# A change to a kernel

A Trainium2 kernel in raw Bass. Each change is traced through the code before it is run; then its result is given, and at the end why.

## The inputs

From the reference program:

~~~python
D_MODEL = 1024
BATCH = 1
SEQ = 512
DEPTH = 1
HEAD_DIM = 64
N_HEADS_A = 8
N_HEADS_B = 8
N_HEADS = N_HEADS_A + N_HEADS_B
D_A = N_HEADS_A * HEAD_DIM
D_B = N_HEADS_B * HEAD_DIM
D_MIX = D_A + D_B
N_IDX_HEADS = 4
IDX_DIM = 64
TOPK_MAX = 256
DIL_PATTERNS = ((128, 1), (512, 4), (2048, 16))
BLOCK = 128
N_BUCKETS = 32
MAX_DISTANCE = 128
EPS = 1e-6
SPLITS = (D_A, D_A, D_A, D_A, N_IDX_HEADS * IDX_DIM, IDX_DIM, N_IDX_HEADS, D_B, D_B, D_B, D_B)
D_IN = sum(SPLITS)
N_HEADS_2 = 8
N_KV = 2
GROUP = N_HEADS_2 // N_KV
ROT_DIM = HEAD_DIM // 4
ROPE_THETA = 500000.0
CMP_BLOCK = 32
CMP_STRIDE = 16
CMP_HIDDEN = 4 * HEAD_DIM
SEL_BLOCK = 64
SEL_TOPK = 16
WINDOW = 512
Q_BLOCK = 128
N_NSA_BRANCHES = 3
ATTN_WIDTH = N_HEADS_2 * HEAD_DIM
KV_WIDTH = N_KV * HEAD_DIM
POOL_WIDTH = 512
POOL_WINDOWS = (2, 4, 8, 16)
POOL_GROUP = POOL_WIDTH // len(POOL_WINDOWS)
D_FF = 4 * D_MODEL
IN_WIDTH = sum(IN_SIZES)
NEG_INF = -1e30
FORCE_SCORE = 1e4
_drawn_inputs = setup_inputs
def setup_inputs(seed=0):
    out = dict(first_inputs(seed))
    for name, value in second_inputs(seed + 1).items():
        if name != "x":
            out[name + "_2"] = value
    return out
def setup_inputs(seed=0):
    import zlib
    import numpy as np
    out = dict(_drawn_inputs(seed))
    spreads = {}
    factors = {'norm_gain': 5.57,
     'rel_bias': 6.114,
     'q_norm_a': 8.0,
     'k_norm_a': 8.0,
     'q_norm_b': 8.0,
     'k_norm_b': 8.0,
     'cmp_pe_k_2': 64.0,
     'cmp_pe_v_2': 64.0,
     'norm_mix_2': 8.0,
     'cmp_k_w1_2': 8.0,
     'cmp_k_w2_2': 8.0,
     'cmp_v_w1_2': 8.0,
     'cmp_v_w2_2': 8.0,
     'w_branch_attn_2': 8.0,
     'pool_scale_2': 25.301,
     'norm_mlp_2': 37.083}
    for name, (base, spread) in spreads.items():
        noise = np.random.default_rng([zlib.crc32(name.encode()), seed]).standard_normal(out[name].shape)
        drawn = base * np.exp(spread * noise) if base else spread * noise
        out[name] = __import__('jax').numpy.asarray(drawn.astype(out[name].dtype))
    for name, factor in factors.items():
        out[name] = (out[name] * factor).astype(out[name].dtype)
    return out
~~~

## The kernel

This version passes the check below. Parts that the changes do not touch are left out, as marked.

~~~python
from contextlib import ExitStack
import numpy as np
import concourse.bass as bass
from concourse import mybir
F32 = mybir.dt.float32
F32R = mybir.dt.float32r
ALU = mybir.AluOpType
ACT = mybir.ActivationFunctionType
AX = mybir.AxisListType
P = 128
S = 512
D = 1024
NT = S // P
KC = D // P
HD = 64
NH = 8
# ... lines 17 to 29 left out
Q2, KV2, KWVG, POOL, MERGE = 0, 512, 1024, 1304, 1816
GATES = 24
G2 = 2
# ... lines 33 to 35 left out
NC = (S - CMP_BLOCK) // CMP_STRIDE + 1
NCP = NC + 1
# ... lines 38 to 41 left out
V_G1, V_G2, V_G3, V_QB, V_KB, V_QA, V_KA, V_PS, V_PEK, V_PEV, V_EPS, V_EPSQ, V_END = np.cumsum(
# ... lines 43 to 46 left out
UNIT = 1024
RAW_UNITS, HI_UNITS = 5, 4
# ... lines 49 to 72 left out
    half = N_BUCKETS // 2
# ... lines 74 to 82 left out
    def cols(a, c, n, at=0, width=512):
# ... lines 84 to 94 left out
def weight_units(w):
    w1, w2 = w["w_in"], w["w_in_2"]
# ... lines 97 to 102 left out
    def nats(a, name, c, n=512):
        return [(name, u, *rows(a, c, n, u)) for u in range(4)]
# ... lines 105 to 112 stand in the diff
    return units, branch
def build(nc, w, out):
    groups = weight_groups(w)
    number = {name: n for n, (name, _) in enumerate(groups)}
    units, branch = weight_units(w)
    unit_of = {(name, k): u for u, (name, k, _, _) in enumerate(units)}
    U2 = unit_of[("kv2", 0)]
# ... lines 120 to 141 left out
    A2 = [(g, i) for g in ("kv2", "kwvg", "q2") for i in range(NT)]
    A2 += [("pool", g) for g in range(4)]
# ... lines 144 to 151 stand in the diff
    A3 = [("ff", c) for c in range(DFF // P)]
    AT = {tile: n for n, tile in enumerate(A1 + A2 + A3)}
    BRANCH = [(0, 1), (1, 1), (0, 0), (1, 0)] + [(e, n) for e in range(2, KC) for n in (1, 0)]
    branch_last = {e: max(BRANCH.index((e, 0)), BRANCH.index((e, 1))) for e in range(KC)}
# ... lines 156 to 164 stand in the diff
    T2 += [("q2", c) for c in range(2)]
    T2 += [("kcT", 0)] + [("ec", n) for n in range(2)]
    AT_STEP = {50: 0, 54: 1, 58: 2}
# ... lines 168 to 174 stand in the diff
        def sb(name, shape):
            return ctx.enter_context(nc.sbuf_tensor(name, shape, F32))
        def sem(name):
            return ctx.enter_context(nc.semaphore(name))
        bank = [ctx.enter_context(nc.psum_tensor(f"bank{b}", [P, 512], F32)) for b in range(8)]
# ... lines 180 to 188 left out
        ARENA = 28900
        arena_at = nc.sbuf_base
        arena = sb("arena", [P, ARENA])
        used = [0]
        def region(n, at=None):
# ... lines 194 to 223 left out
        used[0] = 0
        q2 = region(NT * 512)
# ... lines 226 to 233 left out
        uT_at = used[0]
        uT = region(4 * S).rearrange("p (g s) -> p g s", g=4)
        ptmp_at = used[0]
        ptmp = [region(S) for _ in range(2)]
        ga_at = used[0]
# ... lines 239 to 242 left out
        hidk_at = used[0]
# ... lines 244 to 246 left out
        kcT = region(G2 * NCP).rearrange("p (g c) -> p g c", g=G2)
        vdiag = region(G2 * 4 * HD).rearrange("p (g n) -> p g n", g=G2)
        pmT = uT
        attn = region(NT * 512).rearrange("p (i n) -> p i n", i=NT)
# ... lines 251 to 256 stand in the diff
        ecT = dup[:, 1, :, :, :, :].rearrange("p i g r d -> p (i g r d)")
        ec_of = [ec.rearrange("p (m r c) -> p m r c", r=2, c=NCP)[:, :, n, :] for n in range(2)]
# ... lines 259 to 262 left out
        xn3 = region(2 * D, 18528 + 2 * D).rearrange("p (i n) -> p i n", i=2)
        gfin = region(D, ARENA - D)
        places = {"hT": hT_at, "wring": wring_at, "arena": arena_at}
        def half(name, n, at):
            return nc.alloc_sbuf_tensor_at(name, [P, n], F32R, offset=places[at[0]] + 4 * at[1])
        h_tmp = {"h2": [qk1[:, 1, 3, m, :] for m in (0, 3)], "h3": ptmp}
        h_hi = half("h_hi", KC * S, ("hT", 0))
        h_lo = half("h_lo", KC * S, ("wring", (RAW_UNITS + HI_UNITS) * UNIT))
        h3_lo = half("h3_lo", KC * S, ("arena", 22624))
        a_hi = half("a_hi", 4 * S, ("hT", 0))
        a_lo = half("a_lo", 4 * S, ("hT", 4 * S))
        q2T_hi = half("q2T_hi", 4 * S, ("arena", q2T_at))[:, :].rearrange("p (c s) -> p c s", c=4)
# ... lines 275 to 282 stand in the diff
        u_hi = [half(f"u_hi{n}", UNIT, ("wring", UNIT * (RAW_UNITS + n))) for n in range(HI_UNITS)]
# ... lines 284 to 345 left out
        small2_in = sem("small2_in")
        ckv_in = [sem(f"ckv_in{m}") for m in range(2)]
# ... lines 348 to 362 left out
        a_full = sem("a_full")
        a_free = sem("a_free")
        t_full = sem("t_full")
        t_free = sem("t_free")
        r_full = sem("r_full")
        r_free = sem("r_free")
# ... lines 369 to 385 left out
        side_full = sem("side_full")
        side_free = sem("side_free")
        qk2_hi_done = sem("qk2_hi_done")
        kc_hi_done = sem("kc_hi_done")
        kc_lo_done = sem("kc_lo_done")
# ... lines 391 to 393 left out
        pooled = sem("pooled")
# ... lines 395 to 412 left out
        w2o_lo_done = sem("w2o_lo_done")
# ... lines 414 to 422 stand in the diff
        w_lo_done = sem("w_lo_done")
        ff_hi_done = sem("ff_hi_done")
        ff_lo_done = sem("ff_lo_done")
        relu_done = sem("relu_done")
# ... lines 427 to 432 stand in the diff
        R_BRANCH, R_OUT2, R_FF = 2 * NT, 2 * NT + 2 * KC, 4 * NT + 2 * KC
# ... lines 434 to 454 left out
        def _(sp):
# ... lines 456 to 495 left out
            for n, (name, parts) in enumerate(groups):
# ... lines 497 to 503 left out
                if name == "wo1":
                    for u in range(U2, U2 + RAW_UNITS):
                        load_unit(u)
                    sp.wait_ge(pv_done, NS)
                    for i in range(NT):
                        sp.dma_start(x[:, i, :], w["x"][0, i * P:(i + 1) * P, :]).then_inc(x_in, 16)
                    sp.dma_start(strip0, w["consts"][:, C_STRIP:C_STRIP + S]).then_inc(strip0_in, 16)
                if name == "block2":
                    for u in range(U2 + RAW_UNITS, len(units)):
                        load_unit(u)
                        if u == U2 + 5:
                            sp.wait_ge(zeroed, 1)
# ... lines 516 to 528 stand in the diff
                    for e in range(3, KC):
                        load_branch(e)
                if name == "f1_3":
                    sp.wait_ge(xn_done, 2 * NT)
                    sp.dma_start(gfin, w["norm_final_2"].to_broadcast([P, D])).then_inc(gfin_in, 16)
            for i in range(NT):
                sp.wait_ge(y_done, i + 1)
                sp.dma_start(out[0, i * P:(i + 1) * P, :], x[:, i, :]).then_inc(out_done, 16)
            sp.wait_ge(out_done, 16 * NT)
        def unit_arrived(eng, u):
            eng.wait_ge(unit_in[u % RAW_UNITS], 16 * sum(len(units[m][3]) for m in range(u % RAW_UNITS, u + 1, RAW_UNITS)))
# ... lines 540 to 544 left out
        def _(pe):
            mm = nc.tensor.matmul
            def a_bank(tile):
                n = AT[tile]
                if n >= 2:
                    pe.wait_ge(a_free, n - 1)
                return bank[n % 2]
            def t_bank(tile):
                n = TT[tile]
                if n >= 2:
                    pe.wait_ge(t_free, n - 1)
                return bank[4 + n % 2]
            def three(b, weights, cols, act, rows, weights_first, start, stop):
                (w_high, w_low), (a_high, a_low) = weights, act
                for n, (wt, a) in enumerate(((w_high, a_high), (w_high, a_low), (w_low, a_high))):
                    lhs, rhs = wt[:, cols], a[:, rows]
                    if not weights_first:
                        lhs, rhs = rhs, lhs
                    last = mm(b, lhs, rhs, start=(start and n == 0), stop=(stop and n == 2))
                return last
            def unit(u):
                return u_hi[u % HI_UNITS], u_lo[u % RAW_UNITS]
            def nat_unit(name, k, width=512, tiles=range(NT), behind=None):
                u = unit_of[(name, k)]
                pe.wait_ge(u_lo_done, u + 1)
                for i in tiles:
                    if k == 0:
                        if name == "kb":
# ... lines 573 to 579 stand in the diff
                        last = three(bank[i][:, 0:width], unit(u), slice(c * width, (c + 1) * width), (h_hi, h_lo),
                                     slice((2 * k + c) * S + i * P, (2 * k + c) * S + (i + 1) * P), False,
                                     2 * k + c == 0, 2 * k + c == KC - 1)
                    if k == 3:
                        last.then_inc(a_full, 1)
                    elif i == tiles[-1] and NT - 1 in tiles:
                        last.then_inc(nat_used, 1)
                    if behind is not None:
                        behind(k, i)
            def t_unit(name, e, chunks=range(KC), width=P):
                u = unit_of[(name, e)]
                if chunks[0] == 0:
                    pe.wait_ge(u_lo_done, u + 1)
                    a_bank((name, e))
                for k in chunks:
                    if u == 0:
                        pe.wait_ge(h_lo_done, k + 1)
                    last = three(bank[AT[(name, e)] % 2][0:width, :], unit(u), slice(k * width, (k + 1) * width), (h_hi, h_lo),
                                 slice(k * S, (k + 1) * S), True, k == 0, k == KC - 1)
                if chunks[-1] == KC - 1:
                    last.then_inc(a_full, 1)
# ... lines 601 to 686 left out
            def mixed_transposes(o):
                pe.wait_ge(o_free, o + 1)
                b = t_bank(("mx", o))
                for i in range(NT):
                    last = nc.tensor.transpose(b[:, i * P:(i + 1) * P], qk1[:, o // 4, o % 4, OUTS, i * P:(i + 1) * P], ident)
                last.then_inc(t_full, 1)
            pe.wait_ge(t_free, TT[("qk", "qb", 3)] + 1)
            pe.wait_ge(rel_free, IDX_HEADS * (NT - 1))
            for t in range(0, NS + 4, 2):
                if t == HALF:
                    pe.wait_ge(t_free, TT[("qk", "qa", 3)] + 1)
                if t < NS:
                    if t >= 2:
                        pe.wait_ge(l_done, t)
# ... lines 701 to 721 stand in the diff
                            pe.wait_ge(r_free, r - 3)
                        for k in range(KC):
                            last = product(bank[r % 4][:, :], i, n, k)
                        last.then_inc(r_full, 1)
            h2 = lambda i: h_transposes("h2", xn2, NT, [i])
# ... lines 727 to 729 left out
            def product1(b, i, n, j):
# ... lines 731 to 733 left out
                    pe.wait_ge(mixed_lo_done, j + 1)
                return three(b, (wo_high_of(n, k)[:, 0, :], wo_low_of(n, k)[:, 0, :]), slice(0, 512),
# ... lines 736 to 748 stand in the diff
                nat_unit("q2", k)
            pe.wait_ge(a_free, AT[("kwvg", NT - 1)] + 1)
            for n in range(4):
                if n == 2:
                    pe.wait_ge(rope_done, 1)
                for g in range(G2):
                    b = t_bank(("kv", n, g)) if n < 3 else bank[6 + g]
                    for i in range(NT):
# ... lines 757 to 764 stand in the diff
                b = a_bank((("hidk", "hidv")[m], 0))
                for c in range(2):
                    for j in range(16):
                        last = mm(b[:, 64 * c:64 * c + G2 * NC], ckv[name][:, j, c * P:(c + 1) * P],
                                  blk[m][:, :, :, j].rearrange("p g c -> p (g c)"), start=(j == 0), stop=(j == 15))
                last.then_inc(a_full, 1)
# ... lines 771 to 792 left out
            last.then_inc(a_full, 1)
            for e in range(4, 8):
                if e == 7:
                    pe.wait_ge(kcn_done, 1)
                    b = t_bank(("kcT", 0))
                    for g in range(G2):
                        last = nc.tensor.transpose(b[:, g * NCP:g * NCP + NC], kcn[0:NC, g, :, :].rearrange("p r d -> p (r d)"),
# ... lines 800 to 805 stand in the diff
            for i in range(NT):
                for m in range(NH // 2):
                    at = (i * NH // 2 + m) * NCP
                    k = slice(m // 2 * NCP, (m // 2 + 1) * NCP)
                    for s, (q, kc) in enumerate(((q2T_hi, kcT_hi), (q2T_hi, kcT_lo), (q2T_lo, kcT_hi))):
                        for n in range(2):
                            last = mm(bank[6 + n][:, at:at + NCP], q[rows(n), m, i * P:(i + 1) * P], kc[rows(n), k],
# ... lines 813 to 821 stand in the diff
                pe.wait_ge(cp_done, 2)
                b = t_bank(("ec", n))
                for k in range(4):
                    last = nc.tensor.transpose(b[:, k * P:(k + 1) * P], ec[:, (4 * n + k) * P:(4 * n + k + 1) * P], ident)
                last.then_inc(t_full, 1)
            pe.wait_ge(a_free, AT[("vcmp", 0)] + 1)
            for i in range(NT):
                pe.wait_ge(t_free, TT[("ec", i // 2)] + 1)
# ... lines 830 to 845 left out
            def turn2(u):
# ... lines 847 to 850 left out
                last.then_inc(t_full, 1)
            def value2(u):
# ... lines 853 to 855 left out
                pe.wait_ge(t_free, TT[("pt", NS + u)] + 1)
                if u % NH == 0:
                    pe.wait_ge(o_free, NS // NH + o - 1)
                for j in range(i + 1):
                    last = mm(bank[6 + o % 2][:, h * HD:(h + 1) * HD], probsT2[u % 2][:, j * P:(j + 1) * P], v2[br][:, j, g],
                              start=(j == 0), stop=(j == i))
# ... lines 862 to 871 stand in the diff
                    pair2(t)
# ... lines 873 to 879 left out
                if t in AT_STEP:
# ... lines 881 to 891 stand in the diff
                    pe.wait_ge(r_free, R + at - 3)
                act = (a_hi, a_lo) if n == 0 else (pm_hi, pm_lo)
                for k in range(4):
                    last = three(bank[(R + at) % 4][:, :], (br_hi[e % 2], br_lo[e % 3]), slice((4 * n + k) * P, (4 * n + k + 1) * P),
# ... lines 896 to 906 left out
            h3 = lambda i: h_transposes("h3", xn3, 2 * NT, [i])
# ... lines 908 to 910 left out
            def ff_tile(c, first, end):
                for k in range(KC):
# ... lines 913 to 919 stand in the diff
                a_bank(("ff", c))
# ... lines 921 to 924 left out
            pe.wait_ge(h_lo_done, halves("h3", NT - 1, 1) + 1)
            for c in range(2):
                ff_tile(c, 3 * P, S).then_inc(a_full, 1)
            pe.wait_ge(r_free, R)
# ... lines 929 to 946 left out
        def _(act):
# ... lines 948 to 952 left out
            def take(tile):
                n = AT[tile]
                kind, i = tile[0], tile[1]
# ... lines 956 to 991 left out
                elif kind == "hidv":
                    for c in range(2):
                        for g in range(G2):
                            src = b[:, 64 * c + g * NC:64 * c + (g + 1) * NC].unsqueeze(1).to_broadcast([P, 4, NC])
                            last = run(hidv[:, c, g, :, 0:NC], src, ACT.Gelu_apprx_tanh)
                elif kind == "kcmp":
                    src = b[0:NC, 0:G2 * HD].rearrange("p (g d) -> p g d", g=G2).unsqueeze(2).to_broadcast([NC, G2, 2, HD])
# ... lines 999 to 1056 left out
            def squares(base, r0, i):
                act.wait_ge(ss_done, base + i)
                act.wait_ge(r_free, r0 + 2 * (i + 1))
                run(junk[:, :], x[:, i, :], ACT.Square, accum_out=ss[:, base + i:base + i + 1]).then_inc(ss_done, 1)
                root(base, i)
# ... lines 1062 to 1078 left out
            def dense(tile):
                kind, i = tile[0], tile[1]
# ... lines 1081 to 1140 left out
            for m in range(12, 14):
                wo_high(m)
# ... lines 1143 to 1151 stand in the diff
                    n = TT[("kv", 2, m)] if m < 2 else 0
                    act.wait_ge(*((t_full, n + 1) if m < 2 else (side_full, m - 1)))
                    run(kT2_hi[:, m, :], bank[4 + n % 2 if m < 2 else 4 + m][:, :], ACT.Copy).then_inc(qk2_hi_done, 1)
                else:
                    c = m - 4
                    n = TT[("q2", c)] if c < 2 else 0
                    act.wait_ge(*((t_full, n + 1) if c < 2 else (side_full, c + 1)))
# ... lines 1159 to 1167 stand in the diff
                if kind == "hidk":
                    act.wait_ge(zeroed, 1)
# ... lines 1170 to 1185 stand in the diff
                    attn_high(AT_STEP[t - 1])
                takes(fill2, t)
# ... lines 1188 to 1207 left out
            def unit_hi(m):
                if m % 4 == 0:
                    arrived(act, f"f{1 + m // NF}_{m % NF // 4}")
                if m == 2:
                    act.wait_ge(t_full, TT[("h3", NT - 1, 1)] + 1)
                if m >= NF + 3:
                    act.wait_ge(unit_used, m - NF - 2)
                elif m >= 3:
                    act.wait_ge(a_full, AT[("ff", m - 3)] + 1)
# ... lines 1217 to 1225 stand in the diff
            unit_hi(2)
            def ff_high(k):
                run(ff_hi[k % 3][:, :], ffT[:, k, :], ACT.Copy).then_inc(ff_hi_done, 1)
# ... lines 1229 to 1234 left out
            for k in range(NF):
                if k == 1:
                    act.wait_ge(a_full, A2_END + NF)
# ... lines 1238 to 1250 left out
        def _(dve):
# ... lines 1252 to 1257 left out
            def norm(base, i, xn):
                dve.wait_ge(sq_done, base + i + 1)
                step(v.reciprocal(rs[:, base + i:base + i + 1], rs[:, base + i:base + i + 1]))
                if i >= 2:
                    dve.wait_ge(t_full, TT[("h2" if base == NT else "h3", i - 2, 1)] + 1)
                v.tensor_scalar(xn[:, i % 2, :], x[:, i, :], rs[:, base + i:base + i + 1], None, ALU.mult).then_inc(xn_done, 1)
# ... lines 1264 to 1284 left out
            def low(u):
                dve.wait_ge(u_hi_done, u + 1)
                cols = unit_cols(u)
                v.tensor_tensor(u_lo[u % RAW_UNITS][:, 0:cols], raw_unit(u),
                                u_hi[u % HI_UNITS][:, 0:cols].bitcast(F32), ALU.subtract).then_inc(u_lo_done, 1)
# ... lines 1290 to 1293 left out
            def take_halves(name, i, factor, lo):
                tmps = [h_tmp[name][c].rearrange("p (k s) -> p k s", k=4) for c in range(2)]
                for c in range(2):
                    n = TT[(name, i, c)]
                    if i > 0:
                        dve.wait_ge(h_lo_done, halves(name, i, c) - 1)
                    dve.wait_ge(t_full, n + 1)
                    by = zT[:, 4 * c:4 * c + 4, i * P:(i + 1) * P] if factor is None else \
                        small[:, factor + 4 * c:factor + 4 * c + 4].unsqueeze(2).to_broadcast([P, 4, P])
                    v.tensor_tensor(tmps[c], bank[4 + n % 2][:, :].rearrange("p (k s) -> p k s", k=4), by, ALU.mult).then_inc(t_free, 1)
                for c in range(2):
                    m = halves(name, i, c)
# ... lines 1306 to 1313 stand in the diff
                    v.tensor_tensor(xs, xs, bank[r % 4][:, :], ALU.add).then_inc(r_free, 1)
# ... lines 1315 to 1319 left out
            for k in range(KC):
                dve.wait_ge(h_hi_done, k + 1)
                v.scalar_tensor_tensor(h_lo[:, k * S:(k + 1) * S], bank[k][:, :], small[:, V_G1 + k:V_G1 + k + 1],
                                       h_hi[:, k * S:(k + 1) * S].bitcast(F32), ALU.mult, ALU.subtract).then_inc(h_lo_done, 1)
# ... lines 1324 to 1444 left out
            for u in range(2):
# ... lines 1446 to 1458 stand in the diff
            def rope(view, heads, cos, sin, n=P, tiles=NT):
                x1, x2 = view[:, :, :, 0:ROT], view[:, :, :, ROT:2 * ROT]
                size = tiles * heads * ROT
# ... lines 1462 to 1470 left out
            dve.wait_ge(a_free, AT[("kwvg", NT - 1)] + 1)
            for m in (2, 3):
                last = rope(dup[:, m, :, :, :, :].rearrange("p i g r d -> p i (g r) d"), 4, angles(C_COS, 4), angles(C_SIN, 4))
                if m == 2:
# ... lines 1475 to 1481 stand in the diff
                for g in range(G2):
                    n = TT[("kv", m, g)]
                    dve.wait_ge(t_full, n + 1)
                    for half in range(2):
                        rows = slice(half * HD, (half + 1) * HD)
                        src = bank[4 + n % 2][rows, 16 * half:16 * half + NC * 16].rearrange("p (c j) -> p c j", j=16)
                        pos = small[rows, pe_at:pe_at + 16].unsqueeze(1).to_broadcast([HD, NC, 16])
                        last = v.tensor_tensor(blk[m][rows, g, :, :], src, pos, ALU.add)
# ... lines 1490 to 1502 stand in the diff
            for u in range(16, 20):
                low(U2 + u)
            dve.wait_ge(side_full, 4)
            for c in range(4):
                dve.wait_ge(qk2_hi_done, 4 + c + 1)
# ... lines 1508 to 1514 stand in the diff
            pcos = consts[0:NC, C_PCOS:C_PCOS + ROT].unsqueeze(1).unsqueeze(1).to_broadcast([NC, 1, 4, ROT])
# ... lines 1516 to 1520 left out
            dve.wait_ge(t_full, n + 1)
            dve.wait_ge(zeroed, 1)
            v.tensor_copy(kcT[:, :, 0:NC], bank[4 + n % 2][:, 0:G2 * NCP].rearrange("p (g c) -> p g c", g=G2)[:, :, 0:NC]).then_inc(t_free, 1)
            dve.wait_ge(kc_hi_done, 1)
            v.tensor_tensor(kcT_lo[:, :], kcT.rearrange("p g c -> p (g c)"), kcT_hi[:, :].bitcast(F32), ALU.subtract).then_inc(kc_lo_done, 1)
# ... lines 1526 to 1555 left out
            part = heads(junk[:, 0:512])
            def weigh2(o):
# ... lines 1558 to 1563 left out
                v.tensor_tensor(part, heads(bank[6 + o % 2][:, :]), gr.unsqueeze(2).to_broadcast([P, NH, HD]), ALU.mult).then_inc(o_free, 1)
            def collect2(o):
# ... lines 1566 to 1568 left out
                if o % 2 == 0:
                    step(ins)
# ... lines 1571 to 1581 stand in the diff
            for t in range(0, NS + 6, 2):
                for u in (t, t + 1):
                    if u < NS:
                        n = (steps2[u][0] + 1) * P
                        dve.wait_ge(s_full, NS + u + 1)
                        if u >= 4:
                            dve.wait_ge(t_full, TT[("pt", NS + u - 4)] + 1)
# ... lines 1589 to 1616 left out
            R = 2 * NT
            for at, (e, n) in enumerate(BRANCH):
# ... lines 1619 to 1632 left out
                v.tensor_tensor(m_lo[e][:, :], gaT[:, e, :], m_hi[e][:, :].bitcast(F32), ALU.subtract).then_inc(m_lo_done, 1)
            R += 2 * KC
            NF = DFF // P
            def unit_lo(m):
                dve.wait_ge(w_hi_done, m + 1)
                if m < NF:
                    src, cut = slot(f"f1_{m // 4}")[:, :, (m % 4) * P:(m % 4 + 1) * P], lambda t: t[:, :].rearrange("p (k n) -> p k n", k=KC)
                else:
# ... lines 1641 to 1650 stand in the diff
            R += 2 * NT
            for m in range(2, NF):
                unit_lo(m)
            for k in range(NF):
# ... lines 1655 to 1657 left out
                v.tensor_tensor(ff_lo[k % 3][:, :], ffT[:, k, :], ff_hi[k % 3][:, :].bitcast(F32), ALU.subtract).then_inc(ff_lo_done, 1)
# ... lines 1659 to 1672 left out
        def _(pool):
# ... lines 1674 to 1720 left out
            for n, width in enumerate(POOL_WINDOWS):
                pool.wait_ge(a_free, AT[("pool", n)] + 1)
                src, shift, k = uT[:, n, :], 1, 0
                while shift < width:
# ... lines 1725 to 1727 left out
                    src, shift, k = dst, 2 * shift, k + 1
                g.tensor_tensor(src[:, 0:16], src[:, 0:16], consts[:, C_INV + 16 * n:C_INV + 16 * n + 16], ALU.mult)
                link(g.tensor_scalar(src[:, 16:S], src[:, 16:S], 1.0 / width, None, ALU.mult))
                g.tensor_tensor(uT[:, n, :], src, uT[:, n, :], ALU.subtract).then_inc(pooled, 1)
                pool.wait_ge(pooled, n + 1)
_CONSTANTS = ("consts", "onehot", "vec_add")
_DIRECT = ("x", "rel_bias", "w_in", "w_out", "w_in_2", "cmp_k_w1_2", "cmp_k_w2_2", "cmp_v_w1_2", "cmp_v_w2_2",
           "w_branch_attn_2", "pool_w_2", "w_branch_pool_2", "w_out_2", "w_ff1_2", "w_ff2_2")
def kernel(**inputs):
    from concourse import bacc
    from concourse.bass_utils import run_bass_kernel_spmd
    a = {k: np.asarray(v) for k, v in inputs.items()}
    arrays = dict(zip(_CONSTANTS, shape_constants()))
# ... lines 1741 to 1746 stand in the diff
    blocks = lambda pe: pe[0].reshape(2, 16, HD).transpose(0, 2, 1).reshape(P, 16)
    arrays["small"] = np.ascontiguousarray(np.concatenate(
# ... lines 1749 to 1758 left out
~~~

## The check

Each version is built for the chip and then run in the instruction-level simulator with its race detector on. The run must end, and the outputs must be finite and agree with the reference within bounds. A version can fail by a data race, a semaphore race, a deadlock, NaN or inf, wrong values, a read of memory that it has not written, or a refusal by the build. The simulator fills memory that was never written with NaN and refuses most reads of bytes that still belong to an earlier tile.

## Change 1, to the kernel above

~~~diff
--- before.py
+++ after.py
@@ -105,8 +105,9 @@
     units = many(w1, "qi", QI, 2) + [("ki", 0, HD + IDX_HEADS, [cols(w1, KI, HD + IDX_HEADS)])]
     for name, c in zip(HEADED, (KB, QB, VB, KA, QA, VA)):
         units += nats(w1, name, c)
+    kwvg = [("kwvg", u, 280, [(0, 280, w["w_kwvg"][:, 560 * u:560 * (u + 1)].rearrange("p (k n) -> p k n", n=280))]) for u in range(4)]
     units += many(w1, "zb", ZB) + many(w1, "za", ZA)
-    units += nats(w2, "kv2", KV2) + nats(w2, "kwvg", KWVG, 280) + nats(w2, "q2", Q2)
+    units += nats(w2, "kv2", KV2) + kwvg + nats(w2, "q2", Q2)
     units += many(w2, "pool", POOL) + many(w2, "ga", MERGE, KC) + many(w2, "gb", MERGE + D, KC)
     branch = [[(4 * P * n, 4 * P, P, w[a][:, P * e:P * (e + 1)].rearrange("(k p) n -> p k n", p=P))
                for n, a in enumerate(("w_branch_attn_2", "w_branch_pool_2"))] for e in range(KC)]
@@ -144,8 +145,7 @@
     A2 += [("hidk", 0), ("hidv", 0)]
     A2 += [("ga", e) for e in range(4)]
     A2 += [("kcmp", 0), ("vcmp", 0)]
-    A2 += [("ga", e) for e in range(4, 8)]
-    A2 += [("pm", g) for g in range(4)]
+    A2 += [tile for g in range(4) for tile in (("ga", 4 + g), ("pm", g))]
     A2 += [("gb", e) for e in range(2)]
     A2_DENSE = len(A2)
     A2 += FILL2
@@ -156,9 +156,9 @@
     A1_END, A2_END = len(A1), len(A1) + len(A2)
     T1 = [("wi", 0)] + [("qk", g, i) for g in ("kb", "qb", "ka", "qa") for i in range(NT)]
     for t in range(0, NS + 4, 2):
+        if t % NH == 0 and t >= 16:
+            T1 += [("mx", (t - 16) // NH)]
         T1 += [("pt", t - 2 + n) for n in range(2) if 2 <= t < NS + 2]
-        if t % NH == 6 and t >= 14:
-            T1 += [("mx", (t - 14) // NH)]
     T1 += [("mx", NS // NH - 1)]
     T2 = [("h2", i, c) for i in range(NT) for c in range(2)]
     T2 += [("kv", n, g) for n in range(3) for g in range(G2)]
@@ -168,7 +168,6 @@
     T3 = []
     for t in range(0, NS + 4, 2):
         T3 += [("pt", NS + t - 2 + n) for n in range(2) if 2 <= t < NS + 2]
-        T3 += [("at", AT_STEP[t])] if t in AT_STEP else []
     T3 += [("at", NT - 1)] + [("h3", i, c) for i in range(NT) for c in range(2)]
     TT = {tile: n for n, tile in enumerate(T1 + T2 + T3)}
     with ExitStack() as ctx:
@@ -251,6 +250,7 @@
         ckv = {"ck": gbT.rearrange("p e s -> p (e s)").rearrange("p (k n) -> p k n", n=256),
                "cv": gaT.rearrange("p e s -> p (e s)").rearrange("p (k n) -> p k n", n=256)}
         ccw = region(2 * 2 * HD).rearrange("p (m k d) -> p m k d", m=2, k=2)
+        poolw_at = used[0]
         poolw = region(4 * P).rearrange("p (g d) -> p g d", g=4)
         assert used[0] <= ARENA, used
         ec = dup[:, 0, :, :, :, :].rearrange("p i g r d -> p (i g r d)")
@@ -275,8 +275,13 @@
         q2T_lo = half("q2T_lo", 4 * S, ("arena", 0))[:, :].rearrange("p (c s) -> p c s", c=4)
         kT2_hi = half("kT2_hi", 4 * S, ("arena", kT2_at))[:, :].rearrange("p (m s) -> p m s", m=4)
         kT2_lo = half("kT2_lo", 4 * S, ("arena", 8 * S))[:, :].rearrange("p (m s) -> p m s", m=4)
-        kcT_hi = half("kcT_hi", G2 * NCP, ("arena", hidk_at))
-        kcT_lo = half("kcT_lo", G2 * NCP, ("arena", hidk_at + G2 * NCP))
+        kcT_hi = half("kcT_hi", G2 * NCP, ("arena", hidk_at + G2 * NCP))
+        kcT_lo = half("kcT_lo", G2 * NCP, ("arena", hidk_at + 2 * G2 * NCP))
+        gb_at = ga_at + KC * S
+        uT_hi = half("uT_hi", 4 * S, ("arena", gb_at + 2 * S))
+        uT_lo = half("uT_lo", 4 * S, ("arena", uT_at))
+        poolw_hi = half("poolw_hi", 4 * P, ("arena", gb_at + 6 * S))
+        poolw_lo = half("poolw_lo", 4 * P, ("arena", poolw_at))
         pm_hi = half("pm_hi", 4 * S, ("arena", blk_at))
         pm_lo = half("pm_lo", 4 * S, ("arena", uT_at))
         u_lo = [half(f"u_lo{n}", UNIT, ("wring", UNIT * n)) for n in range(RAW_UNITS)]
@@ -414,9 +419,13 @@
         m_hi_done = sem("m_hi_done")
         m_lo_done = sem("m_lo_done")
         pm_done = sem("pm_done")
+        pool_hi_done = sem("pool_hi_done")
+        pool_lo_done = sem("pool_lo_done")
         pm_lo_done = sem("pm_lo_done")
         at_hi_done = sem("at_hi_done")
         attn_done = sem("attn_done")
+        at_full = sem("at_full")
+        at_free = sem("at_free")
         h_lo_done = sem("h_lo_done")
         h_hi_done = sem("h_hi_done")
         w_hi_done = sem("w_hi_done")
@@ -427,6 +436,8 @@
         dve_step = sem("dve_step")
         y_done = sem("y_done")
         out_done = sem("out_done")
+        def at_bank(i):
+            return bank[i % 2 if i < NT - 1 else 4 + TT[("at", i)] % 2]
         def slot(name, width=512):
             s = number[name] % RING
             return wring[:, s * SLOT:(s + 1) * SLOT].rearrange("p (k n) -> p k n", n=width)
@@ -516,13 +527,12 @@
                             for m, a in enumerate(("cmp_k_w2_2", "cmp_v_w2_2")):
                                 sp.dma_start(ccw[:, m, :, :], w[a].rearrange("(k p) d -> p k d", p=P)).then_inc(small2_in, 16)
                             sp.dma_start(poolw, w["pool_w_2"].rearrange("g c d -> c g d")).then_inc(small2_in, 16)
-                        if U2 + 5 <= u < U2 + 16:
-                            at = u - U2 - 5
-                            for piece in range((3 * at + 1) // 2, min(16, (3 * at + 4) // 2)):
-                                m, half, j = piece // 8, piece // 4 % 2, 4 * (piece % 4)
-                                src = w[("cmp_k_w1_2", "cmp_v_w1_2")[m]][half * D:(half + 1) * D, :]
-                                sp.dma_start(ckv[("ck", "cv")[m]][half * HD:(half + 1) * HD, j:j + 4, :],
-                                             src.rearrange("(j d) n -> d j n", d=HD)[:, j:j + 4, :]).then_inc(ckv_in[m], 16)
+                        if U2 + 9 <= u < U2 + 17:
+                            for piece in range(2 * (u - U2 - 9), 2 * (u - U2 - 9) + 2):
+                                m, j = piece // 8, 2 * (piece % 8)
+                                src = w[("cmp_k_w1_2", "cmp_v_w1_2")[m]]
+                                sp.dma_start(ckv[("ck", "cv")[m]][:, j:j + 2, :], src[:, 256 * j:256 * (j + 2)].rearrange("p (j n) -> p j n", n=256))\
+                                    .then_inc(ckv_in[m], 16)
                     for e in range(3):
                         load_branch(e)
                 if name == "w2o1":
@@ -573,7 +583,7 @@
                             pe.wait_ge(a_free, AT[("qi", 1) if i > 0 else ("ki", 0)] + 1)
                         elif name == "kv2":
                             pe.wait_ge(h_lo_done, halves("h2", i, 1) + 1)
-                            pe.wait_ge(r_free, R_BRANCH)
+                            pe.wait_ge(r_free, R_BRANCH - NT + i + 1)
                         else:
                             pe.wait_ge(a_free, AT[(NATS[NATS.index(name) - 1], i)] + 1)
                     for c in range(2):
@@ -701,21 +711,21 @@
                     pair1(t)
                     fill(fill1, t)
                     fill(fill1, t + 1)
+                if t % NH == 0 and t >= 16:
+                    mixed_transposes((t - 16) // NH)
                 for n in range(2):
                     if 2 <= t < NS + 2:
                         turn1(t - 2 + n)
                     if 4 <= t:
                         value1(t - 4 + n)
-                if t % NH == 6 and t >= 14:
-                    mixed_transposes((t - 14) // NH)
             mixed_transposes(NS // NH - 1)
             pe.wait_ge(a_free, A1_END)
             pe.wait_ge(o_free, NS // NH)
             def residual(r0, ready, product, then):
                 for i in range(NT):
-                    if i >= 2:
-                        then(i - 2)
                     for n in range(2):
+                        if n == 1 and i >= 1:
+                            then(i - 1)
                         ready(i, n)
                         r = r0 + 2 * i + n
                         if r >= 4:
@@ -736,13 +746,13 @@
                              (qk1_half[:, at, c, MIX_HI, :], qk1_half[:, at, c, MIX_LO, :]), slice(i * P, (i + 1) * P),
                              False, j == 0, j == KC - 1)
             residual(0, ready1, product1, h2)
-            h2(2)
-            for k in range(4):
-                nat_unit("kv2", k, tiles=[0, 1])
-                if k == 1:
-                    h2(3)
-            for k in range(4):
-                nat_unit("kv2", k, tiles=[2, 3])
+            nat_unit("kv2", 0, tiles=[0, 1, 2])
+            h2(NT - 1)
+            nat_unit("kv2", 1, tiles=[0, 1, 2])
+            for k in range(2):
+                nat_unit("kv2", k, tiles=[NT - 1])
+            for k in range(2, 4):
+                nat_unit("kv2", k)
             for k in range(4):
                 nat_unit("kwvg", k, 280)
             for k in range(4):
@@ -757,8 +767,7 @@
                         last = nc.tensor.transpose(b[:, i * P:(i + 1) * P],
                                                    dup[:, n, i, g, :, :].rearrange("p r d -> p (r d)"), ident)
                     last.then_inc(t_full if n < 3 else side_full, 1)
-            for g in range(4):
-                t_unit("pool", g)
+                t_unit("pool", n)
             pe.wait_ge(t_free, TT[("kv", 1, G2 - 1)] + 1)
             for m, name in enumerate(("ck", "cv")):
                 pe.wait_ge(ckv_in[m], 16 * 8)
@@ -800,6 +809,9 @@
                                                    ident[0:NC, 0:NC])
                     last.then_inc(t_full, 1)
                 t_unit("ga", e)
+                pe.wait_ge(pool_lo_done, e - 2)
+                three(a_bank(("pm", e - 4))[:, :], (poolw_hi, poolw_lo), slice((e - 4) * P, (e - 3) * P), (uT_hi, uT_lo),
+                      slice((e - 4) * S, (e - 3) * S), True, True, True).then_inc(a_full, 1)
             pe.wait_ge(side_free, 4)
             pe.wait_ge(t_free, TT[("q2", 1)] + 1)
             pe.wait_ge(kc_lo_done, 1)
@@ -813,9 +825,6 @@
                                       start=(s == 0), stop=(s == 2))
                             if (i, m, s) == (NT - 1, NH // 2 - 1, 2):
                                 last.then_inc(cs_full, 1)
-            for g in range(4):
-                pe.wait_ge(pooled, g + 1)
-                mm(a_bank(("pm", g))[:, :], poolw[:, g, :], uT[:, g, :], start=True, stop=True).then_inc(a_full, 1)
             for e in range(2):
                 t_unit("gb", e)
             for n in range(2):
@@ -862,10 +871,14 @@
                 last.then_inc(pv_done, 1)
             def attn_transposes(i):
                 pe.wait_ge(attn_done, i + 1)
-                b = t_bank(("at", i))
+                if i == 0:
+                    pe.wait_ge(a_free, A2_END)
+                if i == 2:
+                    pe.wait_ge(at_free, 1)
+                b = at_bank(i) if i < NT - 1 else t_bank(("at", i))
                 for k in range(4):
                     last = nc.tensor.transpose(b[:, k * P:(k + 1) * P], attn[:, i, k * P:(k + 1) * P], ident)
-                last.then_inc(t_full, 1)
+                last.then_inc(at_full if i < NT - 1 else t_full, 1)
             for t in range(0, NS + 4, 2):
                 if t < NS:
                     pe.wait_ge(l_done, NS + t)
@@ -881,11 +894,13 @@
                     attn_transposes(AT_STEP[t])
             pe.wait_ge(a_free, A2_END)
             pe.wait_ge(pm_lo_done, 4)
+            pe.wait_ge(at_free, NT - 1)
             R = 2 * NT
             for at, (e, n) in enumerate(BRANCH):
-                if at == 2:
+                if at == 1:
                     pe.wait_ge(o_free, 2 * NS // NH)
                     attn_transposes(NT - 1)
+                if at == 2:
                     pe.wait_ge(t_free, TT[("at", NT - 1)] + 1)
                 pe.wait_ge(br_lo_done, e + 1)
                 if at >= 4:
@@ -913,7 +928,6 @@
                     last = three(bank[AT[("ff", c)] % 2][:, first:end], (w_hi[ring3(c)], w_lo[ring3(c)]), slice(k * P, (k + 1) * P),
                                  (h_hi, h3_lo), slice(k * S + first, k * S + end), True, k == 0, k == KC - 1)
                 return last
-            h3(2)
             pe.wait_ge(r_free, R - 2)
             pe.wait_ge(h_lo_done, halves("h3", 2, 1) + 1)
             for c in range(2):
@@ -1143,9 +1157,9 @@
             for u in range(HI_UNITS):
                 high(U2 + u)
             for i in range(NT):
-                squares(NT, 0, i)
                 if i >= 1:
                     input_high("h2", i - 1)
+                squares(NT, 0, i)
             input_high("h2", NT - 1)
             def split_high(m):
                 if m < 4:
@@ -1159,9 +1173,9 @@
                     run(q2T_hi[:, c, :], bank[4 + n % 2 if c < 2 else 4 + c][:, :], ACT.Copy, scale=SCALE).then_inc(qk2_hi_done, 1)
             for tile in A2[:A2_DENSE]:
                 kind, i = tile
-                if tile == ("pool", 0):
-                    for m in range(4):
-                        split_high(m)
+                if tile in (("pool", 2), ("pool", 3)):
+                    for m in range(2):
+                        split_high(2 * (i - 2) + m)
                 if tile == ("ga", 0):
                     for m in range(4, 8):
                         split_high(m)
@@ -1170,16 +1184,22 @@
                 if tile == ("ga", 7):
                     act.wait_ge(t_free, TT[("kcT", 0)] + 1)
                     run(kcT_hi[:, :], kcT.rearrange("p g c -> p (g c)"), ACT.Copy).then_inc(kc_hi_done, 1)
-                if kind == "pm" and i == 0:
+                if tile == ("ga", 4):
+                    act.wait_ge(small2_in, 48)
+                    run(poolw_hi[:, :], poolw.rearrange("p g d -> p (g d)"), ACT.Copy).then_inc(pool_hi_done, 1)
+                    for g in range(4):
+                        act.wait_ge(pooled, g + 1)
+                        run(uT_hi[:, g * S:(g + 1) * S], uT[:, g, :], ACT.Copy).then_inc(pool_hi_done, 1)
+                if tile == ("gb", 0):
                     for n in range(2):
                         act.wait_ge(cl_done, n + 1)
                         run(ec_of[n], ec_of[n], ACT.Exp).then_inc(ce_done, 1)
                 dense(tile)
             def attn_high(i):
-                act.wait_ge(t_full, TT[("at", i)] + 1)
+                act.wait_ge(*((at_full, i + 1) if i < NT - 1 else (t_full, TT[("at", i)] + 1)))
                 act.wait_ge(a_full, A2_END)
                 run(a_hi[:, :].rearrange("p (k s) -> p k s", k=4)[:, :, i * P:(i + 1) * P],
-                    bank[4 + TT[("at", i)] % 2][:, :].rearrange("p (k s) -> p k s", k=4), ACT.Copy).then_inc(at_hi_done, 1)
+                    at_bank(i)[:, :].rearrange("p (k s) -> p k s", k=4), ACT.Copy).then_inc(at_hi_done, 1)
             for t in range(NS):
                 exps(t, steps2, NS, den2, logits2)
                 if t - 1 in AT_STEP:
@@ -1217,9 +1237,9 @@
                 src, dst = unit_raw(m)
                 run(dst, src, ACT.Copy).then_inc(w_hi_done, 1)
             for i in range(NT):
-                squares(2 * NT, R_OUT2, i)
                 if i >= 1:
                     input_high("h3", i - 1)
+                squares(2 * NT, R_OUT2, i)
                 if i in (1, 2):
                     unit_hi(i - 1)
             input_high("h3", NT - 1)
@@ -1306,8 +1326,8 @@
                     dve.wait_ge(h_hi_done, m + 1)
                     part = lambda t: t[:, :].rearrange("p (k s) -> p k s", k=KC)[:, 4 * c:4 * c + 4, i * P:(i + 1) * P]
                     v.tensor_tensor(part(lo), tmps[c], part(h_hi).bitcast(F32), ALU.subtract).then_inc(h_lo_done, 1)
-            def add_x(r0, i):
-                for n in range(2):
+            def add_x(r0, i, halves_of=range(2)):
+                for n in halves_of:
                     r = r0 + 2 * i + n
                     dve.wait_ge(r_full, r + 1)
                     xs = x[:, i, n * 512:(n + 1) * 512]
@@ -1446,13 +1466,13 @@
                 low(U2 + u)
             dve.wait_ge(x_in, 16 * NT)
             for i in range(NT):
-                add_x(0, i)
+                add_x(0, i, [0])
+                if i >= 1:
+                    take_halves("h2", i - 1, V_G2, h_lo)
+                add_x(0, i, [1])
                 norm(NT, i, xn2)
                 if i < 2:
                     low(U2 + 2 + i)
-                if i >= 1 and i < NT - 1:
-                    take_halves("h2", i - 1, V_G2, h_lo)
-            take_halves("h2", NT - 2, V_G2, h_lo)
             take_halves("h2", NT - 1, V_G2, h_lo)
             for u in range(4, 11):
                 low(U2 + u)
@@ -1475,7 +1495,7 @@
                     step(last)
             last.then_inc(rope_done, 1)
             dve.wait_ge(rope_done, 1)
-            for u in range(11, 15):
+            for u in range(11, 13):
                 low(U2 + u)
             for m in range(2):
                 pe_at = (V_PEK, V_PEV)[m]
@@ -1490,13 +1510,14 @@
                         if half == 0:
                             step(last)
                     last.then_inc(t_free, 1)
-            dve.wait_ge(side_full, 2)
+                low(U2 + 13 + m)
             for m in range(4):
-                dve.wait_ge(qk2_hi_done, m + 1)
+                if m == 2:
+                    low(U2 + 15)
+                dve.wait_ge(qk2_hi_done, 2 * (m // 2) + 2)
                 src = bank[4 + TT[("kv", 2, m)] % 2] if m < 2 else bank[4 + m]
                 v.tensor_tensor(kT2_lo[:, m, :], src[:, :], kT2_hi[:, m, :].bitcast(F32), ALU.subtract)\
                     .then_inc(t_free if m < 2 else side_free, 1)
-            low(U2 + 15)
             dve.wait_ge(a_free, AT[("q2", NT - 1)] + 1)
             q2h = q2.rearrange("p (i h d) -> p i h d", i=NT, h=NH)
             rope(q2h, NH, angles(C_COS, NH), angles(C_SIN, NH)).then_inc(rope_done, 1)
@@ -1508,7 +1529,14 @@
                 src = bank[4 + TT[("q2", c)] % 2] if c < 2 else bank[4 + c]
                 v.scalar_tensor_tensor(q2T_lo[:, c, :], src[:, :], SCALE, q2T_hi[:, c, :].bitcast(F32), ALU.mult, ALU.subtract)\
                     .then_inc(t_free if c < 2 else side_free, 1)
-            for u in range(20, 24):
+            low(U2 + 20)
+            dve.wait_ge(pool_hi_done, 1)
+            v.tensor_tensor(poolw_lo[:, :], poolw.rearrange("p g d -> p (g d)"), poolw_hi[:, :].bitcast(F32), ALU.subtract).then_inc(pool_lo_done, 1)
+            for g in range(4):
+                dve.wait_ge(pool_hi_done, g + 2)
+                v.tensor_tensor(uT_lo[:, g * S:(g + 1) * S], uT[:, g, :], uT_hi[:, g * S:(g + 1) * S].bitcast(F32), ALU.subtract)\
+                    .then_inc(pool_lo_done, 1)
+            for u in range(21, 24):
                 low(U2 + u)
             dve.wait_ge(a_free, AT[("kcmp", 0)] + 1)
             dve.wait_ge(rope_done, 2)
@@ -1571,11 +1599,11 @@
                 else:
                     ins.then_inc(attn_done, 1)
             def attn_low(i):
-                n = TT[("at", i)]
                 dve.wait_ge(at_hi_done, i + 1)
                 part = lambda a: a[:, :].rearrange("p (k s) -> p k s", k=4)
-                v.tensor_tensor(part(a_lo)[:, :, i * P:(i + 1) * P], part(bank[4 + n % 2]),
-                                part(a_hi)[:, :, i * P:(i + 1) * P].bitcast(F32), ALU.subtract).then_inc(t_free, 1)
+                v.tensor_tensor(part(a_lo)[:, :, i * P:(i + 1) * P], part(at_bank(i)),
+                                part(a_hi)[:, :, i * P:(i + 1) * P].bitcast(F32), ALU.subtract)\
+                    .then_inc(at_free if i < NT - 1 else t_free, 1)
             dve.wait_ge(co_free, NT)
             dve.wait_ge(pooled, len(POOL_WINDOWS))
             dve.wait_ge(strip0_in, 16)
@@ -1641,10 +1669,11 @@
                     src, cut = slot(f"f2_{(m - NF) // 4}", D)[:, (m - NF) % 4, :], lambda t: t[:, :]
                 v.tensor_tensor(cut(w_lo[ring3(m)]), src, cut(w_hi[ring3(m)]).bitcast(F32), ALU.subtract).then_inc(w_lo_done, 1)
             for i in range(NT):
-                add_x(R, i)
-                norm(2 * NT, i, xn3)
+                add_x(R, i, [0])
                 if i >= 1:
                     take_halves("h3", i - 1, V_G3, h3_lo)
+                add_x(R, i, [1])
+                norm(2 * NT, i, xn3)
                 if i in (1, 2):
                     unit_lo(i - 1)
             take_halves("h3", NT - 1, V_G3, h3_lo)
@@ -1741,6 +1770,9 @@
     for name in _DIRECT:
         arr = a[name]
         arrays[name] = np.ascontiguousarray(arr if name in ("x", "rel_bias") else arr[0])
+    arrays["w_kwvg"] = np.ascontiguousarray(a["w_in_2"][0][:, KWVG:KWVG + 280].reshape(KC, P, 280).transpose(1, 0, 2).reshape(P, KC * 280))
+    for name in ("cmp_k_w1_2", "cmp_v_w1_2"):
+        arrays[name] = np.ascontiguousarray(a[name][0].reshape(2, 16, HD, 256).transpose(0, 2, 1, 3).reshape(P, 16 * 256))
     arrays["norm_final_2"] = np.ascontiguousarray(a["norm_final_2"].reshape(1, D))
     per_chunk = lambda g: g.reshape(-1, P).T
     per_head = lambda g: np.concatenate([g[0], g[0]])[:, None]
~~~

### Trace

1. Hunks in order:
- `kwvg` units come from a packed array.
- A2 interleaves `ga` 4..7 with `pm` 0..3.
- T1 states `mx` under another condition; T3 loses `at` 0..2.
- New aliases `uT_hi`, `uT_lo`, `poolw_hi`, `poolw_lo`; `kcT_hi`/`kcT_lo` shift by 64.
- New semaphores `pool_hi_done`, `pool_lo_done`, `at_full`, `at_free`; new `at_bank`.
- `ckv` DMAs are re-cut.
- The `kv2` bank wait is per tile.
- `mixed_transposes` and `residual` are reordered.
- `kv2` tiles, `pool`, `pm` and `attn_transposes` are re-placed on PE.
- ACT and DVE orders follow; the host packs three arrays.

2. T1. The `AT_STEP` keys reach 58 and `mixed_transposes` indexes `qk1[:, o // 4, o % 4]`, so NS is 64. Before, `mx` 0 followed the `pt` tiles of t=14. Now it precedes those of t=16. The last looped one was t=62 and is t=64, index 6 both times, so the list is identical. On PE, `mx` 0 now follows pair 16, in the same relative order to the turns. DVE's consuming lines are left out.

3. Packed `kwvg`. The host gives [p, k, n] with row k*128+p. Unit u takes columns 560u..560u+560, chunks 2u and 2u+1, matching the slice `(2 * k + c) * S`. `unit_arrived` counts `len(units[m][3])` = 1 part. The unpacking lines are left out; third field 280 parallels `HD + IDX_HEADS` for `ki`.

4. `ckv`. The row is (half*16+j)*64+d. The host transpose gives partition half*64+d and free j*256+n, as before. Units 9..16 issue 2 pieces each, 16 in all, 8 per m, against `16 * 8`. Could unit 16's load wait for `hidk`? Its raw slot last held unit 11, a `q2` unit, which PE uses earlier. No cycle.

5. Residual. PE at i=1: product r=2, h2(0), product r=3. DVE: add r=2, `take_halves` 0, add r=3, norm 1. ACT: `input_high` 0, then squares 1. h2(0) needs norm 0, which needs squares 0, already earlier on ACT. At i=3 PE issues r=6, h2(2), r=7; DVE adds 6, takes 2, adds 7. Norm 3's wait for h2(1) is met. Block 3 is alike; `residual` now issues h3(2), so the removed `h3(2)` is not lost. `h_hi` is written slightly earlier, but the old order also wrote it while later products ran.

6. `kv2` banks. `R_BRANCH` is 8, so tile i waits `r_free` 5, 6, 7, 8. Bank i's last residual is r=4+i, freed at count 5+i: exact. Tile 2 needs `take_halves` 2, done after add r=6, independent of h2(3). `nat_used` fires only where `NT - 1 in tiles`, so once each for k=0, 1 (tile 3) and k=2. `a_full` comes at k=3 in order 0..3.

7. Pool interleave. PE: kv0, pool0, kv1, pool1, kv2, pool2, kv3, pool3. DVE: low 11, 12, blk 0, low 13, blk 1, low 14. pool0 needs low 12; kv1 needs blk 0 to free banks; pool1 needs low 13; kv2 needs blk 1; pool2 needs low 14. ACT splits kT2 0, 1 before taking pool2, after PE's kv2, and 2, 3 before taking pool3, after kv3. `a_bank` for pool3 needs only pool1 taken. No cycle appears. The high calls for units 13..15 are left out, but the old DVE order already needed high 14 before ACT passed pool0.

8. Removed wait `dve.wait_ge(side_full, 2)`. Can `kT2_lo` at 8*S overwrite `dup` before PE transposes it? `dup[:, n]` spans 1024 words; the start of `dup` is left out, yet right after the 4S-word `q2`, n=2 would sit at 8S..10S and n=3 at 10S..12S. m=0,1 wait count 2, meaning ACT saw both kv2 transposes. m=2,3 wait count 4, reached only after ACT met `side_full` 2. `dve.wait_ge(qk2_hi_done, 2 * (m // 2) + 2)` closes it, and ACT has also finished each bank before DVE reads it.

9. Pool operand split. ACT at `ga` 4 waits `small2_in` 48 (two `ccw`, one `poolw`), then writes `poolw_hi`, and each `uT_hi` after `pooled` g+1. By the names and sizes `uT_hi` lies in gbT rows 2..5 and `poolw_hi` in row 6; that region's lines are left out. The old content there is `ck`, read by PE for `hidk`, which ACT has taken already. gb 0, 1 land outside it, and later gb tiles are taken after pm3. `uT_lo` overwrites `uT` in place after `pool_hi_done` g+2, when ACT has read it and Pool has finished it. The subtraction is elementwise at equal addresses, and `tensor_tensor` has no 2-port mode, by the Trainium skill's VectorE page, so there is no split-order hazard.

10. PE waits `pool_lo_done` e-2: 2, 3, 4, 5; DVE gives 1 for weights and 1 per g. ACT's `pm` g result overwrites `uT[:, g]` only after `a_full`, when the matmuls have read `uT_lo` g. Operands are F32R on both sides, and start is set only on the first of three.

11. Order around it. DVE: low 20, `pool_lo` 1..5, low 21..23, `kcn`. PE ga4 needs low 20 only, pm0 then needs 2. ACT makes all pool highs before taking ga4, so neither waits on the other. PE's kcT transpose follows pm2; ACT's wait for it at ga7 follows the take of pm2. Exp moved to gb0: `cl_done` depends on cs matmuls, which now follow pm3 and precede gb0. That is consistent.

12. kcT halves at hidk_at+64 and +128. The second may reach `hidv`; PE's `vcmp` read ended before ACT passes `vcmp`, and ga7 follows. Both are written before cs reads them through `kc_lo_done`.

13. `at` banks. `at` 0, 1 go to banks 0, 1 after `a_free` A2_END; `at` 2 reuses bank 0 after `at_free` 1. The branch loop waits `at_free` 3 before banks 0..3. `at` 3 stays in the t ring and frees through `t_free`, so T3's loss of three matches three fewer increments. Moving it to at==1 touches bank 4 or 5 only; `at` 2 of BRANCH waits for its low half.

14. Does `a_free` A2_END at t=50 deadlock? ACT must take every fill tile no later than its t=50, since at t=51 it waits `at_full` 1 before `takes(fill2, t)`. Pair 50 is issued before the transpose, so exps 50 and 51 can run. The fill schedule is left out. ACT already needed all fills issued (`a_full` A2_END) at t=51; whether they were also taken is not printed.

15. Weighing. No printed line shows a fault. The riskiest new access is the in-place `uT_lo` over `uT`, closed by `dve.wait_ge(pool_hi_done, g + 2)`. The remaining doubts are the fill schedule at t=50 (deadlock) and the unseen placement of gbT. A pass is forecast.

Verdict before the run: it passes the check (chance of passing: 77 in 100).

### Result

The version passed the check. It also gave the right result on a Trainium2 chip.

## Why change 1 passed

A near version failed with a data race:

~~~text
RaceCondition: Single-core race (core 0)
WRITE(pm_hi_64) without proper synchronization with prior op READ(kcT_hi_58) which is DVE instruction #548, but this WRITE is only synchronized with DVE instructions through #547.
Prior Instruction I-9147 : DVE TensorTensor wait:S[kc_hi_done]>=1 out=[dt.float32r@kcT_lo_59_set:[[64, 128], [1, 64]]] in=[dt.float32@arena_set+25504:[[28900, 128], [1, 64]], dt.float32@kcT_hi_58_set:[[64, 128], [1, 64]]] op=AluOpType.subtract  update:S[kc_lo_done]++1
[cut]
~~~

From that version to this one:

~~~diff
--- before.py
+++ after.py
@@ -276,6 +276,6 @@
         kT2_hi = half("kT2_hi", 4 * S, ("arena", kT2_at))[:, :].rearrange("p (m s) -> p m s", m=4)
         kT2_lo = half("kT2_lo", 4 * S, ("arena", 8 * S))[:, :].rearrange("p (m s) -> p m s", m=4)
-        kcT_hi = half("kcT_hi", G2 * NCP, ("arena", hidk_at))
-        kcT_lo = half("kcT_lo", G2 * NCP, ("arena", hidk_at + G2 * NCP))
+        kcT_hi = half("kcT_hi", G2 * NCP, ("arena", hidk_at + G2 * NCP))
+        kcT_lo = half("kcT_lo", G2 * NCP, ("arena", hidk_at + 2 * G2 * NCP))
         gb_at = ga_at + KC * S
         uT_hi = half("uT_hi", 4 * S, ("arena", gb_at + 2 * S))
@@ -879,5 +879,5 @@
                 for k in range(4):
                     last = nc.tensor.transpose(b[:, k * P:(k + 1) * P], attn[:, i, k * P:(k + 1) * P], ident)
-                last.then_inc(at_full, 1)
+                last.then_inc(at_full if i < NT - 1 else t_full, 1)
             for t in range(0, NS + 4, 2):
                 if t < NS:
@@ -1197,5 +1197,5 @@
                 dense(tile)
             def attn_high(i):
-                act.wait_ge(at_full, i + 1)
+                act.wait_ge(*((at_full, i + 1) if i < NT - 1 else (t_full, TT[("at", i)] + 1)))
                 act.wait_ge(a_full, A2_END)
                 run(a_hi[:, :].rearrange("p (k s) -> p k s", k=4)[:, :, i * P:(i + 1) * P],
~~~

The easiest place to break is the 64 words of `kcT_hi`, now that `pm` tiles are taken between `ga` tiles. `pm_hi` spans 4*S = 2048 words from `blk_at`. Two `blk` buffers of 2*31*16 = 992 words make 1984, so if `hidk` follows them, as the near message implies, `pm_hi` covers exactly `hidk_at` to `hidk_at + 64`. The region lines themselves are left out.

The near version put `kcT_hi` on those words. ACT fills it at `("ga", 7)`, and the next dense tile is `("pm", 3)`. PE now issues that matmul before its `pe.wait_ge(kc_lo_done, 1)`, so nothing behind `a_full` covers DVE's `kcT_lo` subtract. The message names this pair: WRITE(pm_hi_64) against READ(kcT_hi_58), I-9147, ordered only through DVE #547 while the read is #548. The later score matmuls also read `kcT_hi`, so overwritten values are likely there; not run.

`half("kcT_hi", G2 * NCP, ("arena", hidk_at + G2 * NCP))` starts it where `pm_hi` ends, and `kcT_lo` moves up by another 64. Before the change the old address was safe because PE issued the `pm` matmuls after the `kc_lo_done` wait and after the score matmuls.

The deciding rule comes from the code and the message: an engine's write through one alias of the same bytes needs a wait or an explicit drain that covers every earlier reader.

The trace in hindsight. The forecast of a pass came from checks that hold, but the decisive one is missing. Step 12 placed the halves at "hidk_at+64 and +128" and considered only `hidv` and the score reads. It never asked what `pm_hi`, 2048 words from `blk_at`, reaches once pm3 is issued before the `kc_lo_done` wait. Step 15 named `uT_lo` over `uT` as the riskiest access; the near run shows that the `kcT` shift was needed.

Steps 8, 9, 12 and 14 leaned on left-out region or fill lines. The result settles the deadlock doubt of step 14, and the pass shows no race from the gbT placement. The hardware run also gave the right result.

To carry over. When a tile's work is moved ahead of a semaphore wait, list every alias whose word range its output covers, including a tail past the named region, and check that each reader formerly covered by that wait is still ordered or no longer overlaps.
